# A change to a kernel

A Trainium2 kernel in raw Bass. Each change is traced through the code before it is run; then its result is given, and at the end why.

## The inputs

From the reference program:

~~~python
D_MODEL = 1024
BATCH = 1
SEQ = 256
DEPTH = 2
N_MEM = 256
D_MIX = D_MODEL
HGRN_DK = 128
HGRN_DV = 128
HGRN_WIDTH = D_MIX // 2
HGRN_HEADS = HGRN_WIDTH // HGRN_DV
HGRN_KW = HGRN_HEADS * HGRN_DK
FOX_DH = 64
FOX_WIDTH = D_MIX - HGRN_WIDTH
FOX_HEADS = FOX_WIDTH // FOX_DH
CHUNK = 64
Q_BLOCK = 128
D_FF = 2816
CROSS_HEADS = 4
CROSS_DH = D_MODEL // CROSS_HEADS
EPS = 1e-6
N_IN = 2 * HGRN_KW + 2 * HGRN_WIDTH + 3 * FOX_WIDTH + FOX_HEADS
HEAD_DIM = 64
ROPE_THETA = 500000.0
ROT_DIMS = HEAD_DIM // 4
NORM_EPS = 1e-6
MASK_BIG = 1e30
NSA_HEADS = 8
NSA_KV_GROUPS = 2
NSA_HPG = NSA_HEADS // NSA_KV_GROUPS
CMP_LEN = 32
CMP_STRIDE = 16
CMP_HIDDEN = 2 * HEAD_DIM
SEL_LEN = 64
SEL_TOPN = 16
SEL_LOCAL = 2
WIN_LEN = 512
DIL_HEADS = 8
DIL_PAIRS = ((128, 1), (512, 4), (2048, 16))
MLA_HEADS = 16
MLA_Q_RANK = 256
MLA_KV_RANK = 128
MLA_NOPE = 64
MLA_ROPE = 32
MLA_V = 64
NSA_Q_W = NSA_HEADS * HEAD_DIM
NSA_KV_W = NSA_KV_GROUPS * HEAD_DIM
NSA_GATE_W = 3 * NSA_HEADS
def setup_inputs(seed=0):
    out = dict(first_inputs(seed))
    for name, value in second_inputs(seed + 1).items():
        if name != "x":
            out[name + "_2"] = value
    return out
def setup_inputs(seed=0):
    import zlib
    import numpy as np
    out = dict(_drawn_inputs(seed))
    spreads = {}
    factors = {'cross_norm': 7.37,
     'mem_norm': 4.362,
     'ffn1_norm_2': 4.638,
     'ffn2_norm_2': 5.34,
     'mix_norm_2': 5.552,
     'nsa_cmp_pos_k_2': 8.0,
     'mla_q_norm_2': 8.0,
     'mla_kv_norm_2': 8.0,
     'final_norm_2': 8.08,
     'nsa_cmp_pos_v_2': 2.952}
    for name, (base, spread) in spreads.items():
        noise = np.random.default_rng([zlib.crc32(name.encode()), seed]).standard_normal(out[name].shape)
        drawn = base * np.exp(spread * noise) if base else spread * noise
        out[name] = jnp.asarray(drawn.astype(out[name].dtype))
    for name, factor in factors.items():
        out[name] = (out[name] * factor).astype(out[name].dtype)
    return out
~~~

## The kernel

This version passes the check below. Parts that the changes do not touch are left out, as marked.

~~~python
import numpy as np
import concourse.bass as bass
from concourse import mybir
F32 = mybir.dt.float32
ALU = mybir.AluOpType
ACTF = mybir.ActivationFunctionType
AX = mybir.AxisListType
P = 128
D = 1024
S = 256
NT = S // P
KT = D // P
DEPTH = 2
D_FF = 2816
FB = D_FF // P
EPS = 1e-6
HEADS_H, DH_H = 4, 128
HEADS_F, DH_F = 8, 64
CH = 16
BL = 64
CROSS_HEADS, CROSS_DH = 4, 256
NEG = -1e30
LN_FLOOR = 43.0
HD = 64
ROT = HD // 4
CMP_LEN, CMP_STRIDE = 32, 16
NCMP = S // CMP_STRIDE - CMP_LEN // CMP_STRIDE + 1
MLA_H, MLA_NOPE, MLA_ROPE, MLA_V = 16, 64, 32, 64
MLA_QR, MLA_KR = 256, 128
MLA_QK = MLA_NOPE + MLA_ROPE
THETA = 500000.0
DIL_PAIRS = ((128, 1), (512, 4), (2048, 16))
NSLOT = 2
SLOT = KT * 512
def shape_constants():
    f = np.float32
    q = np.arange(S)[:, None]
    k = np.arange(S)[None, :]
    causal = np.where(k <= q, 0.0, NEG).astype(f)
    count = np.zeros((S, S), int)
    for window, dil in DIL_PAIRS:
        count += (k <= q) & ((q - k) % dil == 0) & ((q - k) // dil <= window // dil)
    dilated = np.where(count > 0, np.log(np.maximum(count, 1)), NEG).astype(f)
    tiles = lambda m: np.ascontiguousarray(m.reshape(NT, P, -1).transpose(1, 0, 2))
    end = np.arange(NCMP) * CMP_STRIDE + CMP_LEN - 1
    seen = (end[None, :] <= q).astype(f)
    def rotary(rows, start, dims):
        inv = (f(THETA) ** (-np.arange(0, dims, 2, dtype=f) / f(dims))).astype(f)
        ang = np.arange(S, dtype=f)[:, None] * inv[None, :]
        cos, sin = np.ones((rows, S), f), np.zeros((rows, S), f)
        swap = np.zeros((rows, rows), f)
        half = dims // 2
        for a in start:
# ... lines 54 to 63 left out
    c2, t, s = np.meshgrid(np.arange(2), np.arange(CH), np.arange(CH), indexing="ij")
    pick = ((p[:, None] % 32 == (c2 * CH + s).reshape(1, -1)) & (s <= t).reshape(1, -1)).astype(f)
    rows = np.zeros((HEADS_F, HEADS_F, P), f)
    for h in range(HEADS_F):
        rows[h, h, :] = 1.0
    return {
        "ident": np.eye(P, dtype=f),
        "causal": tiles(causal),
        "dilated": tiles(dilated),
# ... lines 73 to 76 left out
        "pick": pick,
        "rows": rows,
    }
class Counter:
    def __init__(self, nc, name):
        self.sem = nc.alloc_semaphore(name)
        self.n = 0
    def __call__(self, instruction, by=1):
        instruction.then_inc(self.sem, by)
        self.n += by
        return (self, self.n)
    @property
    def now(self):
        return (self, self.n)
def program(nc, a, c, out):
    PE, ACT, DVE, POOL, SP = nc.tensor, nc.scalar, nc.vector, nc.gpsimd, nc.sync
    pe, act, dve, pool = (Counter(nc, n) for n in ("pe", "act", "dve", "pool"))
    ring_load = [Counter(nc, f"ring_load{s}") for s in range(NSLOT)]
    gu_load = [Counter(nc, f"gate_up_load{s}") for s in range(2)]
    dn_load = [Counter(nc, f"down_load{s}") for s in range(2)]
    misc_load = Counter(nc, "misc_load")
    stored = Counter(nc, "stored")
    counters = [pe, act, dve, pool, *ring_load, *gu_load, *dn_load, misc_load, stored]
    waited = {}
    def wait(eng, *tokens):
        for counter, value in tokens:
            key = (eng, counter)
            if value > waited.get(key, 0):
                eng.wait_ge(counter.sem, value)
                waited[key] = value
    def sb(name, shape):
        return nc.alloc_sbuf_tensor(name, shape, F32)
    psum = nc.alloc_psum_tensor("psum", [P, 8, 512], F32)
    bank_free = [[] for _ in range(8)]
    turn = [0]
    def bank():
        b = turn[0] % 8
        turn[0] += 1
        wait(PE, *bank_free[b])
        bank_free[b] = []
        return b
    x = sb("x", [P, NT, D])
    hat = sb("hat", [P, NT, D])
    hT = sb("hT", [P, KT, S])
    mem_hat = sb("mem_hat", [P, NT, D])
    ring = sb("ring", [P, NSLOT, SLOT])
    gu_w = sb("gu_w", [P, 2, 2, KT, P])
    dn_w = sb("dn_w", [P, 2, D])
    gate = sb("gate", [P, 2, S])
    hidden = sb("hidden", [P, 2, S])
    ident = sb("ident", [P, P])
    gains = sb("gains", [P, 8, DEPTH, KT])
    layer_gains = sb("layer_gains", [P, 5, KT])
    small = sb("small", [P, 16])
    lb = sb("lb", [P, DEPTH, HEADS_H])
    layer_lb = sb("layer_lb", [P, 3, HEADS_H])
    layer_out_norm = sb("layer_out_norm", [P, 1])
    fox_bias = sb("fox_bias", [HEADS_F, DEPTH])
    layer_fox_bias = sb("layer_fox_bias", [HEADS_F, 1])
    power = sb("power", [P, 8])
    ones = sb("ones", [P, 256])
    stat = sb("stat", [P, 64])
    ARENA = 28 * 1024 + 256
    arena = sb("arena", [P, ARENA])
    def carve():
        at = [0]
        def take(*shape):
            n = int(np.prod(shape))
            v = arena[:, at[0]:at[0] + n]
            at[0] += n
            assert at[0] <= ARENA, at[0]
            if len(shape) == 1:
                return v
            names = " ".join("abcd"[:len(shape)])
            return v.rearrange(f"p ({names}) -> p {names}", **dict(zip("abcd", shape)))
        take.at = at
        return take
    def bc(ap, *shape):
        while len(ap.shape) < len(shape) + 1:
            ap = ap.unsqueeze(len(ap.shape))
        return ap.to_broadcast([ap.shape[0], *shape])
    def flat(ap):
        names = " ".join("abcd"[:len(ap.shape) - 1])
        return ap.rearrange(f"p {names} -> p ({names})")
    slot_free = [[] for _ in range(NSLOT)]
    slot_turn = [0]
    def load_weights(*sources):
        s = slot_turn[0] % NSLOT
        slot_turn[0] += 1
        wait(SP, *slot_free[s])
        at, views = 0, []
        for src in sources:
            k, n = src.shape[1], src.shape[2]
            v = ring[:, s, at:at + k * n].rearrange("p (k n) -> p k n", k=k)
            at += k * n
            assert at <= SLOT
            token = ring_load[s](SP.dma_start(v, src), 16)
            views.append(v)
        return views, s, token
    def by_rows(w):
        return w.rearrange("(k p) n -> p k n", p=P)
    def inverse_rms(ss, n, dims, token):
        wait(DVE, token)
        t = dve(DVE.tensor_scalar(ss, ss, 1.0 / dims, EPS, ALU.mult, ALU.add))
        wait(POOL, t)
        return pool(POOL.tensor_tensor(ss, ss, power[0:ss.shape[0], 0:n], ALU.pow))
    def normalise(src, dst, width, *tokens):
        ss = stat[:, 0:NT]
        wait(ACT, *tokens)
        wait(DVE, *tokens)
        for i in range(NT):
            t = act(ACT.activation(dst[:, i, 0:width], src[:, i, 0:width], ACTF.Square,
                                   accum_out=stat[:, i:i + 1]))
        t = inverse_rms(ss, NT, width, t)
        wait(DVE, t)
        return [dve(DVE.tensor_scalar(dst[:, i, 0:width], src[:, i, 0:width], stat[:, i:i + 1],
                                      None, ALU.mult)) for i in range(NT)]
    def transposed(src, n, gain, dst, tokens):
        done = []
        wait(PE, *tokens)
        for k in range(n):
            b = bank()
            for i in range(NT):
                t = PE.transpose(psum[:, b, i * P:(i + 1) * P], src[:, i, k * P:(k + 1) * P], ident[:, :])
            t = pe(t)
            eng, count = (ACT, act) if k % 2 == 0 else (DVE, dve)
            wait(eng, t)
            if k % 2 == 0:
                u = act(ACT.activation(dst[:, k, :], psum[:, b, 0:S], ACTF.Copy, scale=gain(k)))
            else:
                u = dve(DVE.tensor_scalar(dst[:, k, :], psum[:, b, 0:S], gain(k), None, ALU.mult))
            bank_free[b] = [u]
            done.append(u)
        return done
    def norm_transposed(src, gain, *tokens):
        t = normalise(src, hat, D, *tokens)
        return transposed(hat, KT, gain, hT, t)
    def project_T(w, c0, m, inputs, n_k=KT, dst0=0):
        b = bank()
        for k in range(n_k):
            t = PE.matmul(psum[0:m, b, 0:S], w[:, k, c0:c0 + m], inputs[:, k, :],
                          start=(k == 0), stop=(k == n_k - 1))
        return b, pe(t)
    def project_N(w, c0, n, i, inputs, n_k=KT):
        b = bank()
        for k in range(n_k):
            t = PE.matmul(psum[:, b, 0:n], inputs[:, k, i * P:(i + 1) * P], w[:, k, c0:c0 + n],
                          start=(k == 0), stop=(k == n_k - 1))
        return b, pe(t)
    def copy_out(dst, src, b, token, eng=ACT):
        wait(eng, token)
        if eng is ACT:
            t = act(ACT.activation(dst, src, ACTF.Copy))
        else:
            t = dve(DVE.tensor_copy(dst, src))
        bank_free[b] = [t]
        return t
    def add_projection(w_src, inputs, tokens, n_k=KT):
        done = []
        for half in range(2):
            (w,), s, lt = load_weights(by_rows(w_src)[:, :, half * 512:(half + 1) * 512])
            wait(PE, lt, *tokens)
            for i in range(NT):
                b, t = project_N(w, 0, 512, i, inputs, n_k)
                wait(DVE, t)
                xs = x[:, i, half * 512:(half + 1) * 512]
                u = dve(DVE.tensor_tensor(xs, psum[:, b, :], xs, ALU.add))
                bank_free[b] = [u]
                done.append(u)
            slot_free[s] = [t]
        return done
    ffn_free = {"gu": [[], []], "dn": [[], []]}
    def ffn(wg, wu, wd, gain, *tokens):
        wgv, wuv = by_rows(wg), by_rows(wu)
        ACC, GU = (0, 1, 2, 3), (4, 5)
        def load_gate_up(b, s):
            gu_load[s](SP.dma_start(gu_w[:, s, 0, :, :], wgv[:, :, b * P:(b + 1) * P] if isinstance(b, int)
                                    else wgv[:, :, bass.ds(b * P, P)]), 16)
            gu_load[s](SP.dma_start(gu_w[:, s, 1, :, :], wuv[:, :, b * P:(b + 1) * P] if isinstance(b, int)
                                    else wuv[:, :, bass.ds(b * P, P)]), 16)
        def load_down(b, s):
            dn_load[s](SP.dma_start(dn_w[:, s, :], wd[b * P:(b + 1) * P, :] if isinstance(b, int)
                                    else wd[bass.ds(b * P, P), :]), 16)
        for s in range(2):
            wait(SP, *ffn_free["gu"][s])
            load_gate_up(s, s)
            wait(SP, *ffn_free["dn"][s])
            load_down(s, s)
        ht = norm_transposed(x, gain, *tokens)
        wait(PE, *ht)
        for b in range(8):
            wait(PE, *bank_free[b])
            bank_free[b] = []
        pe0, act0, dve0 = pe.n, act.n, dve.n
        gu0 = [gu_load[s].n - 32 for s in range(2)]
        dn0 = [dn_load[s].n - 16 for s in range(2)]
        def gate_up(s):
            for j in range(2):
                for k in range(KT):
                    t = PE.matmul(psum[:, GU[s], j * S:(j + 1) * S], gu_w[:, s, j, k, :], hT[:, k, :],
                                  start=(k == 0), stop=(k == KT - 1))
            pe(t)
        def activate(s):
            act(ACT.activation(gate[:, s, :], psum[:, GU[s], 0:S], ACTF.Silu))
        def combine(s):
            dve(DVE.tensor_tensor(hidden[:, s, :], gate[:, s, :], psum[:, GU[s], S:2 * S], ALU.mult))
        def down(s, first=False, last=False):
            for i in range(NT):
                for half in range(2):
                    t = PE.matmul(psum[:, ACC[2 * i + half], :], hidden[:, s, i * P:(i + 1) * P],
                                  dn_w[:, s, half * 512:(half + 1) * 512], start=first, stop=last,
                                  skip_group_check=True)
            pe(t)
        for s in range(2):
            PE.wait_ge(gu_load[s].sem, gu0[s] + 32)
            gate_up(s)
            ACT.wait_ge(pe.sem, pe0 + s + 1)
            activate(s)
            DVE.wait_ge(act.sem, act0 + s + 1)
            combine(s)
        PE.wait_ge(dve.sem, dve0 + 1)
        PE.wait_ge(dn_load[0].sem, dn0[0] + 16)
        down(0, first=True)
        n_iter = (FB - 2) // 2
        with nc.Fori(0, n_iter) as i:
            for s in range(2):
                SP.wait_ge(pe.sem, i * 4 + (pe0 + 1 + s))
                load_gate_up(i * 2 + (2 + s), s)
                SP.wait_ge(pe.sem, i * 4 + (pe0 + 3 + 2 * s))
                load_down(i * 2 + (2 + s), s)
                PE.wait_ge(gu_load[s].sem, i * 32 + (gu0[s] + 64))
                PE.wait_ge(dve.sem, i * 2 + (dve0 + 1 + s))
                gate_up(s)
                PE.wait_ge(dve.sem, i * 2 + (dve0 + 2 + s))
                PE.wait_ge(dn_load[1 - s].sem, i * 16 + (dn0[1 - s] + (32 if s else 16)))
                down(1 - s)
                ACT.wait_ge(pe.sem, i * 4 + (pe0 + 4 + 2 * s))
                ACT.wait_ge(dve.sem, i * 2 + (dve0 + 1 + s))
                activate(s)
                DVE.wait_ge(act.sem, i * 2 + (act0 + 3 + s))
                DVE.wait_ge(pe.sem, i * 4 + (pe0 + 3 + 2 * s))
                combine(s)
        pe.n, act.n, dve.n = pe0 + 3 + 4 * n_iter, act0 + 2 + 2 * n_iter, dve0 + 2 + 2 * n_iter
        for s in range(2):
            gu_load[s].n = gu0[s] + 32 * (1 + n_iter)
            dn_load[s].n = dn0[s] + 16 * (1 + n_iter)
        PE.wait_ge(dve.sem, dve.n)
        PE.wait_ge(dn_load[1].sem, dn_load[1].n)
        down(1, last=True)
        for s in range(2):
            ffn_free["gu"][s] = ffn_free["dn"][s] = [pe.now]
        done = []
        DVE.wait_ge(pe.sem, pe.n)
        for i in range(NT):
            for half in range(2):
                xs = x[:, i, half * 512:(half + 1) * 512]
                u = dve(DVE.scalar_tensor_tensor(xs, psum[:, ACC[2 * i + half], :], 0.5, xs, ALU.mult, ALU.add))
                bank_free[ACC[2 * i + half]] = [u]
                done.append(u)
        for b in GU:
            bank_free[b] = [dve.now, act.now]
        return done
    def attention(units, take, causal=True):
        NB = 3
        segs = [(0, P), (P, S)] if causal else [(0, S), (S, S)]
        width = segs[-1][0] + segs[-1][1]
        score = take(2, 512)
        prob = take(NB, 512)
        probT = take(NB, 512)
        mx, nb, sums, inv = (take(NB, NT) for _ in range(4))
        state = [dict() for _ in units]
        free = {"score": [[]] * 2, "prob": [[]] * NB, "probT": [[]] * NB}
        def softmax(n):
            u, st, r = units[n], state[n], n % NB
            if "before" in u:
                u["before"]()
            b = bank()
            wait(PE, *u.get("tokens", []))
            for i, (at, w) in enumerate(segs):
                parts = [(q[:, i * P:(i + 1) * P], k[:, 0:w]) for q, k in u["qk"]]
                parts += [(l, rr[:, 0:w]) for l, rr in u.get("extra", [])]
                for j, (l, rr) in enumerate(parts):
                    t = PE.matmul(psum[:, b, at:at + w], l, rr, start=(j == 0), stop=(j == len(parts) - 1),
                                  skip_group_check=True)
            t = pe(t)
            wait(DVE, t, *free["score"][n % 2], *free["prob"][r])
            if causal:
                src = score[:, n % 2, :]
                for i, (at, w) in enumerate(segs):
                    t = dve(DVE.tensor_tensor_reduce(src[:, at:at + w], psum[:, b, at:at + w], u["mask"][:, i, 0:w],
                                                     u["scale"], NEG, ALU.add, ALU.max, mx[:, r, i:i + 1]))
                bank_free[b] = [t]
                scale = 1.0
            else:
                src = psum[:, b, :]
                t = dve(DVE.tensor_reduce(mx[:, r, :], src.rearrange("p (i k) -> p i k", i=NT), AX.X, ALU.max))
                scale = u["scale"]
            wait(DVE, t)
            t = dve(DVE.tensor_scalar(nb[:, r, :], mx[:, r, :], -scale, None, ALU.mult))
            wait(ACT, t)
            for i, (at, w) in enumerate(segs):
                t = act(ACT.activation(prob[:, r, at:at + w], src[:, at:at + w], ACTF.Exp, bias=nb[:, r, i:i + 1],
                                       scale=scale, accum_out=sums[:, r, i:i + 1]))
            if not causal:
                bank_free[b] = [t]
            free["score"][n % 2] = [t]
            wait(DVE, t)
            t = dve(DVE.reciprocal(inv[:, r, :], sums[:, r, :]))
            wait(DVE, t)
            if "gate" in u:
                t = dve(DVE.tensor_tensor(inv[:, r, :], inv[:, r, :], u["gate"], ALU.mult))
                wait(DVE, t)
            for i, (at, w) in enumerate(segs):
                t = dve(DVE.tensor_scalar(prob[:, r, at:at + w], prob[:, r, at:at + w], inv[:, r, i:i + 1],
                                          None, ALU.mult))
            st["prob"] = t
        def transpose(n):
            st, r = state[n], n % NB
            b = bank()
            wait(PE, st["prob"])
            for i, (at, w) in enumerate(segs):
                for kt in range(w // P):
                    o = i * P if kt == 0 else (S if causal else S + i * P)
                    t = PE.transpose(psum[:, b, o:o + P], prob[:, r, at + kt * P:at + (kt + 1) * P], ident[:, :])
            t = pe(t)
            free["prob"][r] = [t]
            wait(ACT, *free["probT"][r])
            st["probT"] = copy_out(probT[:, r, 0:width], psum[:, b, 0:width], b, t)
        def weigh(n):
            u, st, r = units[n], state[n], n % NB
            wait(PE, st["probT"])
            t = u["pv"](probT[:, r, :])
            free["probT"][r] = [t]
# ... lines 410 to 416 left out
    def pair_outputs(outT, tokens_out, tile0=0):
        open_bank = {}
        def pv(h, v, probT, first=True, last=True, more=()):
            j, r = h // 2, (h % 2) * HD
            if j not in open_bank:
                open_bank[j] = bank()
            o = psum[r:r + HD, open_bank[j], 0:S]
            parts = [(v(0), probT[:, 0:S], o), (v(1), probT[:, S:S + P], o[:, P:S])]
            parts += [(l, rr, o) for l, rr in more]
            for n, (l, rr, oo) in enumerate(parts):
                t = PE.matmul(oo, l, rr, start=(first and n == 0), stop=(last and n == len(parts) - 1),
                              skip_group_check=True)
            t = pe(t)
            if last and h % 2 == 1:
                tokens_out.append(copy_out(outT[:, tile0 + j, :], psum[:, open_bank[j], 0:S], open_bank[j], t, DVE))
            return t
        return pv
    def hybrid_mixer(l, tokens):
        take = carve()
        w_in = by_rows(a["w_in"][l])
        head = lambda: take(HEADS_H, S)
        q, k, t1, t2, q1, q2 = (head() for _ in range(6))
        early = take(4 * HEADS_H * S)
# ... lines 440 to 442 left out
        g0 = take(HEADS_H, S + 1)
        k1_at = take.at[0]
        k1 = take(HEADS_H, S // BL, BL // CH, BL)
        take(32)
# ... lines 447 to 454 left out
        pick = take(512)
        rows = take(HEADS_F, P)
        mask = take(NT, S)
        oT = hat[:, :, :].rearrange("p i (k n) -> p (i k) n", k=4)
        fz, fu, fc = t1[0:HEADS_F, 0, :], t1[0:HEADS_F, 1, :], take(S)[0:HEADS_F, :]
        fm = take(S)[0:HEADS_F, :]
        wait(SP, pe.now, act.now, dve.now, pool.now)
        wait(ACT, pe.now, dve.now, pool.now)
        ld = misc_load(SP.dma_start(pick, c["pick"]), 16)
        ld = misc_load(SP.dma_start(rows[0:HEADS_F], c["rows"]), 16)
        ld = misc_load(SP.dma_start(mask, c["causal"]), 16)
        wait(POOL, pe.now, act.now, dve.now)
        for v in (k1, diag, aT):
            zero = pool(POOL.memset(v, 0.0))
        zero = pool(POOL.memset(g0[:, :, 0:1], 0.0))
        ht = norm_transposed(x, lambda kt: layer_gains[:, 1, kt:kt + 1], *tokens)
        wait(PE, *ht)
        wait(ACT, *ht)
        for part, dst in ((0, q), (1, z)):
            (w,), s, lt = load_weights(w_in[:, :, part * 512:(part + 1) * 512])
            wait(PE, lt)
            for h in range(HEADS_H):
                b, t = project_T(w, h * P, P, hT)
                wait(ACT, t)
                e = act(ACT.activation(dst[:, h, :], psum[:, b, 0:S], ACTF.Silu if part == 0 else ACTF.Copy))
                bank_free[b] = [e]
            slot_free[s] = [t]
        z_ready = e
        lbv, oml, lb0 = (bc(layer_lb[:, j, :], HEADS_H, S) for j in range(3))
        def V(ins, *need):
            return dve(ins)
        side = []
        tok = {}
        def gates():
            wait(ACT, z_ready)
            t = act(ACT.activation(flat(u), flat(z), ACTF.Abs))
            wait(ACT, t)
            tu = act(ACT.activation(flat(u), flat(u), ACTF.Exp, scale=-1.0))
            wait(DVE, z_ready)
            dve(DVE.tensor_scalar(flat(m), flat(z), 0.0, None, ALU.is_ge))
            wait(DVE, tu)
            dve(DVE.tensor_scalar(flat(d), flat(u), 1.0, None, ALU.add))
            wait(DVE, dve.now)
            dve(DVE.scalar_tensor_tensor(flat(t1), flat(u), -1.0, flat(m), ALU.add, ALU.mult))
# ... lines 499 to 503 left out
        def log_forget():
            wait(ACT, dve.now)
            tl = act(ACT.activation(flat(q1), flat(d), ACTF.Ln))
            wait(DVE, dve.now)
            dve(DVE.tensor_scalar(flat(u), flat(u), float(np.exp(-LN_FLOOR)), None, ALU.max))
            dve(DVE.tensor_scalar(flat(q2), flat(z), LN_FLOOR, 0.0, ALU.add, ALU.min))
            wait(DVE, dve.now)
# ... lines 511 to 514 left out
            wait(DVE, dve.now)
            dve(DVE.tensor_tensor(flat(t1), flat(u), flat(t1), ALU.subtract))
            wait(DVE, dve.now)
            t = dve(DVE.tensor_tensor(t1, t1, lbv, ALU.add))
            wait(ACT, t)
            t = act(ACT.activation(flat(t2), flat(t1), ACTF.Ln))
            wait(DVE, tl)
            dve(DVE.tensor_tensor(flat(q2), flat(q2), flat(q1), ALU.subtract))
            wait(DVE, t, dve.now)
            dve(DVE.tensor_tensor(flat(t2), flat(t2), flat(q2), ALU.add))
            wait(DVE, dve.now, zero)
            for h in range(HEADS_H):
                tok["g"] = dve(DVE.tensor_tensor_scan(g0[:, h, 1:S + 1], ones[:, 0:S], t2[:, h, :], 0.0,
                                                      ALU.mult, ALU.add))
        def decayed():
            wait(DVE, tok["g"])
            for dst, n in ((q1, CH), (q2, BL)):
                v4 = lambda ap: ap.rearrange("p h (c t) -> p h c t", t=n)
                dve(DVE.tensor_tensor(v4(dst), v4(g0[:, :, 1:S + 1]),
                                      bc(g0[:, :, 0:S:n], HEADS_H, S // n, n), ALU.subtract))
                wait(ACT, dve.now)
                act(ACT.activation(flat(dst), flat(dst), ACTF.Exp))
            gk = g0[:, :, 1:S + 1].rearrange("p h (c s) -> p h c s", s=BL)
            kk = k.rearrange("p h (c s) -> p h c s", s=BL)
            for I in range(1, BL // CH):
                n = CH * I
                dve(DVE.tensor_tensor(k1[:, :, :, I, 0:n], bc(g0[:, :, n:S:BL], HEADS_H, S // BL, n),
                                      gk[:, :, :, 0:n], ALU.subtract))
                wait(ACT, dve.now)
                for h in range(HEADS_H):
                    act(ACT.activation(k1[:, h, :, I, 0:n], k1[:, h, :, I, 0:n], ACTF.Exp))
            at = 0
            for cc in range(1, S // BL):
                n = BL * cc
                dve(DVE.tensor_tensor(k2[:, :, at:at + n], bc(g0[:, :, n:n + 1].rearrange("p h o -> p (h o)"), HEADS_H, n),
                                      g0[:, :, 1:n + 1], ALU.subtract))
                at += n
            wait(ACT, dve.now)
            act(ACT.activation(flat(k2), flat(k2), ACTF.Exp))
            wait(DVE, act.now)
            dve(DVE.tensor_tensor(flat(q1), flat(q1), flat(q), ALU.mult))
            dve(DVE.tensor_tensor(flat(q2), flat(q2), flat(q), ALU.mult))
            for I in range(1, BL // CH):
                n = CH * I
                dve(DVE.tensor_tensor(k1[:, :, :, I, 0:n], k1[:, :, :, I, 0:n], kk[:, :, :, 0:n], ALU.mult))
            at = 0
            for cc in range(1, S // BL):
                n = BL * cc
                tok["k"] = dve(DVE.tensor_tensor(k2[:, :, at:at + n], k2[:, :, at:at + n], k[:, :, 0:n], ALU.mult))
                at += n
        xd_free = [[]]
        dg_free = [[], []]
        def diagonal(h):
            n = S // CH
            g3 = g0[:, h, 1:S + 1].rearrange("p (c t) -> p c t", t=CH)
            over_s = lambda ap: bc(ap, n, CH, CH)
            over_t = lambda ap: ap.unsqueeze(2).to_broadcast([P, n, CH, CH])
            wait(DVE, tok["g"], *xd_free[0])
# ... lines 573 to 594 left out
            xd_free[0] = [t]
            wait(DVE, dve.now, zero, *dg_free[h % 2])
            dv = diag[:, h % 2, :].rearrange("p (T n) -> p T n", T=NT)
            for j in range(4):
# ... lines 599 to 601 left out
        at_free = [[], []]
        def linear_head(h, dt, vh_ready):
            b = bank()
            wait(PE, tok["k"])
# ... lines 606 to 621 left out
            t = pe(t)
            wait(DVE, t, dt, zero, *at_free[h % 2])
            dst, dg = aT[:, h % 2, :], diag[:, h % 2, :]
            for cs in (slice(BL, S), slice(S + BL, S + P)):
# ... lines 626 to 668 left out
        bank_free[b] = [tz]
# ... lines 670 to 672 left out
        act(ACT.activation(fu, fu, ACTF.Exp, scale=-1.0))
        wait(ACT, act.now)
        act(ACT.activation(fu, fu, ACTF.Ln, bias=1.0))
# ... lines 676 to 700 left out
        for h in range(HEADS_F):
            r = slice((h % 2) * HD, (h % 2) * HD + HD)
            units.append(dict(
                qk=[(qf[r, h // 2, :], kf[r, h // 2, :])],
                extra=[(rows[0:HEADS_F, h, :], fm)],
                mask=mask, scale=float(DH_F) ** -0.5, tokens=[fox_c, parts["fk"], parts["fq"], ld],
                pv=lambda pT, h=h: (wait(PE, parts["fv"]), pv(h, lambda kt: vf[:, kt, h * HD:(h + 1) * HD], pT))[1]))
        room = carve()
        room.at[0] = k1_at
        attention(units, room)
        return add_projection(a["w_out"][l], oT, done + fox_done)
    def cross_attention(l, tokens):
        take = carve()
        memT, qT, kT, oT = (take(KT, S) for _ in range(4))
        vm = take(NT, D)
        wait(PE, pe.now, act.now, dve.now, pool.now)
        mt = transposed(mem_hat, KT, lambda kt: layer_gains[:, 3, kt:kt + 1], memT, [dve.now, act.now])
        wait(PE, *mt)
        def features(name, inputs, dst):
            for half in range(2):
                (w,), s, lt = load_weights(by_rows(a[name][l])[:, :, half * 512:(half + 1) * 512])
                wait(PE, lt)
                for j in range(4):
                    b, t = project_T(w, j * P, P, inputs)
                    e = copy_out(dst[:, half * 4 + j, :], psum[:, b, 0:S], b, t)
                slot_free[s] = [t]
            return e
        kt_ready = features("cross_wk", memT, kT)
        for half in range(2):
# ... lines 730 to 735 left out
        ht = norm_transposed(x, lambda kt: layer_gains[:, 2, kt:kt + 1], *tokens)
        wait(PE, *ht)
        q_ready = features("cross_wq", hT, qT)
        done = []
        def pv(pT, h):
            b = bank()
            wait(PE, v_ready)
            for j in range(2):
                for kt in range(NT):
                    f0 = h * CROSS_DH + j * P
                    t = PE.matmul(psum[:, b, j * S:(j + 1) * S], vm[:, kt, f0:f0 + P], pT[:, kt * S:(kt + 1) * S],
                                  start=(kt == 0), stop=(kt == 1), skip_group_check=True)
            t = pe(t)
            done.append(copy_out(flat(oT[:, 2 * h:2 * h + 2, :]), psum[:, b, :], b, t, DVE))
            return t
# ... lines 751 to 753 left out
        attention(units, take, causal=False)
        return add_projection(a["cross_wo"][l], oT, done)
    def rotate(dst, src, rows, cos, sin, swap, tmp, b, token, *need):
        wait(ACT, token, *need)
        raw = act(ACT.activation(tmp[0:rows, 0, :], src, ACTF.Copy))
        bank_free[b] = [raw]
# ... lines 760 to 764 left out
        bank_free[b2] = [dve.now]
        dve(DVE.tensor_tensor(dst, tmp[0:rows, 0, :], cos, ALU.mult))
        wait(DVE, dve.now)
        return dve(DVE.tensor_tensor(dst, dst, tmp[0:rows, 1, :], ALU.add))
    def even_mixer(tokens, gain):
        take = carve()
        w_in = by_rows(a["ev_w_in_2"][0])
# ... lines 772 to 791 left out
        oT = hat[:, :, :].rearrange("p i (k n) -> p (i k) n", k=4)
        wait(SP, pe.now, act.now, dve.now, pool.now)
        for dst, src in ((cos, c["cos_p"]), (sin, c["sin_p"]), (swap, c["swap_p"]), (causal, c["causal"]),
                         (dilated, c["dilated"]), (seen, c["seen"]), (unseen, c["unseen"]),
                         (w2[:, 0, :], a["nsa_cmp_k_w2_2"][0]), (w2[:, 1, :], a["nsa_cmp_v_w2_2"][0])):
            ld = misc_load(SP.dma_start(dst, src), 16)
        for j, name in enumerate(("nsa_cmp_pos_k_2", "nsa_cmp_pos_v_2")):
            for half in range(2):
                ld = misc_load(SP.dma_start(posr[0:CMP_LEN, j, half * HD:(half + 1) * HD], a[name][0]), 16)
        wait(ACT, pe.now, dve.now, pool.now)
        ht = norm_transposed(x, gain, *tokens)
        wait(PE, *ht)
        wait(PE, ld)
        wait(DVE, ld)
# ... lines 806 to 811 left out
        def rotated(w, c0, dst):
            b, t = project_T(w, c0, P, hT)
            r = tmp_turn[0] % 3
            tmp_turn[0] += 1
            e = rotate(dst, psum[:, b, 0:S], P, cos, sin, swap, tmp[r], b, t, *tmp_free[r])
            tmp_free[r] = [e]
            return t, e
        def doubled(dst, src, tok):
            wait(DVE, tok)
            for g in range(2):
                for half in range(2):
                    t = dve(DVE.tensor_copy(dst[half * HD:(half + 1) * HD, g, :], src[g * HD:(g + 1) * HD, :]))
            return t
# ... lines 825 to 886 left out
        for half in range(2):
            t = dve(DVE.tensor_copy(flat(kcd[half * HD:(half + 1) * HD, :, :]), psum[0:HD, b, 0:2 * NCMP]))
        bank_free[b] = [t]
# ... lines 890 to 897 left out
        scale = float(HD) ** -0.5
# ... lines 899 to 970 left out
        for h in range(8):
            r = slice((h % 2) * HD, (h % 2) * HD + HD)
            units.append(dict(
                qk=[(qb_[r, h // 2, :], kb_[r, h // 2, :])], mask=dilated, scale=scale, tokens=[qb_ready],
                pv=lambda pT, h=h: (wait(PE, vb_ready),
                                    pv_b(h, lambda kt: vb[:, kt, h * HD:(h + 1) * HD], pT))[1]))
        attention_masks(units, dilated, scale)
        attention(units, take)
        return add_projection(a["ev_w_out_2"][0], oT, done)
    def attention_masks(units, dilated, scale):
        wait(DVE, dve.now)
        t = dve(DVE.tensor_scalar(flat(dilated), flat(dilated), 1.0 / scale, None, ALU.mult))
        wait(DVE, t)
    def mla_mixer(tokens, gain):
        take = carve()
# ... lines 986 to 993 left out
        NQ = 4
# ... lines 995 to 997 left out
        rows = MLA_QK
        wait(SP, pe.now, act.now, dve.now, pool.now)
        for dst, src in ((cos[0:rows], c["cos_m"]), (sin[0:rows], c["sin_m"]), (swap[0:rows], c["swap_m"]),
                         (mask, c["causal"])):
            ld = misc_load(SP.dma_start(dst, src), 16)
        wait(ACT, pe.now, dve.now, pool.now)
        wait(POOL, pe.now, act.now, dve.now)
        zero = pool(POOL.memset(kr_n, 0.0))
        ht = norm_transposed(x, gain, *tokens)
        wait(PE, *ht)
        wait(DVE, ld)
        (w,), s, lt = load_weights(by_rows(a["mla_w_in_2"][0]))
# ... lines 1010 to 1027 left out
        ct = transposed(ch, 3, lambda kt: small[:, 10 + kt:11 + kt], cT, [t])
        wait(DVE, zero, e)
        for i in range(NT):
            t = dve(DVE.tensor_copy(kr_n[:, i, MLA_NOPE:MLA_QK], cn[:, i, 384:416]))
# ... lines 1032 to 1040 left out
        for half in range(2):
# ... lines 1042 to 1051 left out
        scale = float(MLA_QK) ** -0.5
        def make(h):
            r = h % NQ
            unit = dict(qk=[(qh[0:rows, r, :], kh[0:rows, r, :])], mask=mask, scale=scale, tokens=[])
            def before():
                b, t = project_T(wq, h * MLA_QK, MLA_QK, cT, n_k=2)
                wait(DVE, *qk_free[r])
# ... lines 1059 to 1070 left out
            def weigh(pT):
                wait(PE, v_ready)
                t = pv(h, lambda kt: vn[:, kt, h * HD:(h + 1) * HD], pT)
                qk_free[r] = [t]
                return t
# ... lines 1076 to 1078 left out
        return add_projection(a["mla_w_out_2"][0], oT, done)
    def final_norm(w, dst, tokens):
        take = carve()
        wide = take(D)
        wait(SP, pe.now, act.now, dve.now, pool.now)
        ld = misc_load(SP.dma_start(wide, w.unsqueeze(0).to_broadcast([P, D])), 16)
        t = normalise(x, hat, D, *tokens)
        wait(DVE, *t, ld)
        return [dve(DVE.tensor_tensor(dst[:, i, :], hat[:, i, :], wide, ALU.mult)) for i in range(NT)]
# ... lines 1088 to 1133 left out
    first, last = counters[0].sem.num, counters[-1].sem.num
    assert last - first == len(counters) - 1
    def restart():
        nc.all_engine_barrier(sems_to_clear=range(first, last + 1))
        waited.clear()
        for counter in counters:
            counter.n = 0
        for lst in (bank_free, slot_free, ffn_free["gu"], ffn_free["dn"]):
            for n in range(len(lst)):
                lst[n] = []
    wait(SP, pe.now, act.now, dve.now, pool.now)
    restart()
    with nc.Fori(0, DEPTH) as l:
# ... lines 1147 to 1157 left out
        t = ffn(a["ffn2_w_gate"][l], a["ffn2_w_up"][l], a["ffn2_w_down"][l],
                lambda kt: layer_gains[:, 4, kt:kt + 1], *t)
        wait(SP, *t, pe.now, act.now, dve.now, pool.now)
        restart()
    t = final_norm(a["final_norm"], x, [])
# ... lines 1163 to 1171 left out
def kernel(**inputs):
# ... lines 1173 to 1176 left out
    for group, given, names in ((ins, inputs, "in"), (consts, shape_constants(), "const")):
        for name in given:
            v = np.ascontiguousarray(given[name])
            arrays[f"{names}_{name}"] = v
            group[name] = nc.dram_tensor(f"{names}_{name}", v.shape, mybir.dt.from_np(v.dtype), kind="ExternalInput").ap()
    out = nc.dram_tensor("out", (1, S, D), F32, kind="ExternalOutput").ap()
# ... lines 1183 to 1186 left out
~~~

## The check

Each version is built for the chip and then run in the instruction-level simulator with its race detector on. The run must end, and the outputs must be finite and agree with the reference within bounds. A version can fail by a data race, a semaphore race, a deadlock, NaN or inf, wrong values, a read of memory that it has not written, or a refusal by the build. The simulator fills memory that was never written with NaN and refuses most reads of bytes that still belong to an earlier tile.

## Change 1, to the kernel above

~~~diff
--- before.py
+++ after.py
@@ -2,6 +2,7 @@
 import concourse.bass as bass
 from concourse import mybir
 F32 = mybir.dt.float32
+F32R = mybir.dt.float32r
 ALU = mybir.AluOpType
 ACTF = mybir.ActivationFunctionType
 AX = mybir.AxisListType
@@ -137,8 +138,10 @@
     ones = sb("ones", [P, 256])
     stat = sb("stat", [P, 64])
     ARENA = 28 * 1024 + 256
-    arena = sb("arena", [P, ARENA])
-    def carve():
+    arena_at = (nc.sbuf_base + 31) // 32 * 32
+    arena = nc.alloc_sbuf_tensor_at("arena", [P, ARENA], F32, offset=arena_at)
+    arena_r = nc.alloc_sbuf_tensor_at("arena_r", [P, ARENA], F32R, offset=arena_at)
+    def carve(arena=arena):
         at = [0]
         def take(*shape):
             n = int(np.prod(shape))
@@ -249,82 +252,157 @@
     def ffn(wg, wu, wd, gain, *tokens):
         wgv, wuv = by_rows(wg), by_rows(wu)
         ACC, GU = (0, 1, 2, 3), (4, 5)
+        take = carve(arena_r)
+        gu_hi, gu_lo = take(2, 2, KT * P), take(2, 2, KT * P)
+        dn_hi, dn_lo = take(2, D), take(2, D)
+        hid_hi, hid_lo = take(2, S), take(2, S)
+        hT_hi, hT_lo = take(KT, S), take(KT, S)
+        def block(v, b):
+            return v[:, :, bass.ds(b * P, P)] if not isinstance(b, int) else v[:, :, b * P:(b + 1) * P]
         def load_gate_up(b, s):
-            gu_load[s](SP.dma_start(gu_w[:, s, 0, :, :], wgv[:, :, b * P:(b + 1) * P] if isinstance(b, int)
-                                    else wgv[:, :, bass.ds(b * P, P)]), 16)
-            gu_load[s](SP.dma_start(gu_w[:, s, 1, :, :], wuv[:, :, b * P:(b + 1) * P] if isinstance(b, int)
-                                    else wuv[:, :, bass.ds(b * P, P)]), 16)
+            gu_load[s](SP.dma_start(gu_w[:, s, 0, :, :], block(wgv, b)), 16)
+            gu_load[s](SP.dma_start(gu_w[:, s, 1, :, :], block(wuv, b)), 16)
         def load_down(b, s):
-            dn_load[s](SP.dma_start(dn_w[:, s, :], wd[b * P:(b + 1) * P, :] if isinstance(b, int)
-                                    else wd[bass.ds(b * P, P), :]), 16)
+            rows = wd[b * P:(b + 1) * P, :] if isinstance(b, int) else wd[bass.ds(b * P, P), :]
+            dn_load[s](SP.dma_start(dn_w[:, s, :], rows), 16)
+        def hi_gu(s, j):
+            act(ACT.activation(gu_hi[:, s, j, :], flat(gu_w[:, s, j, :, :]), ACTF.Copy))
+        def lo_gu(s, j):
+            dve(DVE.tensor_tensor(gu_lo[:, s, j, :], flat(gu_w[:, s, j, :, :]), gu_hi[:, s, j, :].bitcast(F32),
+                                  ALU.subtract))
+        def hi_dn(s):
+            act(ACT.activation(dn_hi[:, s, :], dn_w[:, s, :], ACTF.Copy))
+        def lo_dn(s):
+            dve(DVE.tensor_tensor(dn_lo[:, s, :], dn_w[:, s, :], dn_hi[:, s, :].bitcast(F32), ALU.subtract))
+        def gate_up(s):
+            for j in range(2):
+                for k in range(KT):
+                    w = slice(k * P, (k + 1) * P)
+                    for n, (l, r) in enumerate(((gu_hi, hT_hi), (gu_hi, hT_lo), (gu_lo, hT_hi))):
+                        t = PE.matmul(psum[:, GU[s], j * S:(j + 1) * S], l[:, s, j, w], r[:, k, :],
+                                      start=(k == 0 and n == 0), stop=(k == KT - 1 and n == 2))
+            pe(t)
+        def activate(s):
+            act(ACT.activation(gate[:, s, :], psum[:, GU[s], 0:S], ACTF.Silu))
+        def combine(s):
+            dve(DVE.tensor_tensor(hidden[:, s, :], gate[:, s, :], psum[:, GU[s], S:2 * S], ALU.mult))
+        def hi_hid(s):
+            act(ACT.activation(hid_hi[:, s, :], hidden[:, s, :], ACTF.Copy))
+        def lo_hid(s):
+            dve(DVE.tensor_tensor(hid_lo[:, s, :], hidden[:, s, :], hid_hi[:, s, :].bitcast(F32), ALU.subtract))
+        def down(s, first=False, last=False):
+            for i in range(NT):
+                for n, (l, r) in enumerate(((hid_hi, dn_hi), (hid_hi, dn_lo), (hid_lo, dn_hi))):
+                    for half in range(2):
+                        t = PE.matmul(psum[:, ACC[2 * i + half], :], l[:, s, i * P:(i + 1) * P],
+                                      r[:, s, half * 512:(half + 1) * 512], start=(first and n == 0),
+                                      stop=(last and n == 2), skip_group_check=True)
+            pe(t)
         for s in range(2):
             wait(SP, *ffn_free["gu"][s])
             load_gate_up(s, s)
             wait(SP, *ffn_free["dn"][s])
             load_down(s, s)
-        ht = norm_transposed(x, gain, *tokens)
+        gu0 = [gu_load[s].n - 32 for s in range(2)]
+        dn0 = [dn_load[s].n - 16 for s in range(2)]
+        ht = normalise(x, hat, D, *tokens)
+        wait(ACT, pe.now, dve.now, pool.now)
         wait(PE, *ht)
+        for k in range(KT):
+            b = bank()
+            for i in range(NT):
+                t = PE.transpose(psum[:, b, i * P:(i + 1) * P], hat[:, i, k * P:(k + 1) * P], ident[:, :])
+            t = pe(t)
+            wait(ACT, t)
+            t = act(ACT.activation(hT_hi[:, k, :], psum[:, b, 0:S], ACTF.Copy, scale=gain(k)))
+            wait(DVE, t)
+            t = dve(DVE.scalar_tensor_tensor(hT_lo[:, k, :], psum[:, b, 0:S], gain(k), hT_hi[:, k, :].bitcast(F32),
+                                             ALU.mult, ALU.subtract))
+            bank_free[b] = [t]
+        for s in range(2):
+            wait(ACT, (gu_load[s], gu0[s] + 32))
+            for j in range(2):
+                hi_gu(s, j)
+                wait(DVE, act.now)
+                lo_gu(s, j)
+            wait(SP, dve.now)
+            load_gate_up(2 + s, s)
+            if s == 0:
+                first_block = dve.now
+                wait(ACT, (dn_load[0], dn0[0] + 16))
+                hi_dn(0)
+                wait(DVE, act.now)
+                lo_dn(0)
+                wait(SP, dve.now)
+                load_down(2, 0)
+        wait(PE, t, first_block)
         for b in range(8):
             wait(PE, *bank_free[b])
             bank_free[b] = []
         pe0, act0, dve0 = pe.n, act.n, dve.n
-        gu0 = [gu_load[s].n - 32 for s in range(2)]
-        dn0 = [dn_load[s].n - 16 for s in range(2)]
-        def gate_up(s):
-            for j in range(2):
-                for k in range(KT):
-                    t = PE.matmul(psum[:, GU[s], j * S:(j + 1) * S], gu_w[:, s, j, k, :], hT[:, k, :],
-                                  start=(k == 0), stop=(k == KT - 1))
-            pe(t)
-        def activate(s):
-            act(ACT.activation(gate[:, s, :], psum[:, GU[s], 0:S], ACTF.Silu))
-        def combine(s):
-            dve(DVE.tensor_tensor(hidden[:, s, :], gate[:, s, :], psum[:, GU[s], S:2 * S], ALU.mult))
-        def down(s, first=False, last=False):
-            for i in range(NT):
-                for half in range(2):
-                    t = PE.matmul(psum[:, ACC[2 * i + half], :], hidden[:, s, i * P:(i + 1) * P],
-                                  dn_w[:, s, half * 512:(half + 1) * 512], start=first, stop=last,
-                                  skip_group_check=True)
-            pe(t)
-        for s in range(2):
-            PE.wait_ge(gu_load[s].sem, gu0[s] + 32)
+        def unit(b, s, at, static=None):
+            n = static
+            has = lambda m: n is None or n + m < FB
+            last_of = lambda counter, zero, m: at(5, zero + m) if n is None else counter.n
+            if n is None or n >= 2:
+                PE.wait_ge(dve.sem, at(5, dve0 - 10 + 4))
+            elif n == 1:
+                wait(PE, second_block)
             gate_up(s)
-            ACT.wait_ge(pe.sem, pe0 + s + 1)
+            if n is None or n >= 1:
+                PE.wait_ge(dve.sem, at(5, dve0 - 5 + 3))
+                down(1 - s, first=(n == 1))
+            ACT.wait_ge(pe.sem, pe0 + 1 if n == 0 else at(2, pe0))
+            if n is None or n >= 2:
+                ACT.wait_ge(dve.sem, at(5, dve0 - 10 + 1))
             activate(s)
-            DVE.wait_ge(act.sem, act0 + s + 1)
+            DVE.wait_ge(act.sem, last_of(act, act0, 1))
             combine(s)
-        PE.wait_ge(dve.sem, dve0 + 1)
-        PE.wait_ge(dn_load[0].sem, dn0[0] + 16)
-        down(0, first=True)
-        n_iter = (FB - 2) // 2
+            combined = last_of(dve, dve0, 1)
+            if has(2):
+                ACT.wait_ge(gu_load[s].sem, at(16, gu0[s] + (64 - 16 * s)))
+                hi_gu(s, 0)
+                DVE.wait_ge(act.sem, last_of(act, act0, 2))
+                lo_gu(s, 0)
+            ACT.wait_ge(dve.sem, combined)
+            hi_hid(s)
+            DVE.wait_ge(act.sem, last_of(act, act0, 3))
+            lo_hid(s)
+            if has(2):
+                hi_gu(s, 1)
+                DVE.wait_ge(act.sem, last_of(act, act0, 4))
+                lo_gu(s, 1)
+            if has(1):
+                ACT.wait_ge(dn_load[1 - s].sem, at(8, dn0[1 - s] + (16 if s == 0 else 24)))
+                if n is None or n >= 1:
+                    ACT.wait_ge(pe.sem, at(2, pe0 + 1))
+                hi_dn(1 - s)
+                DVE.wait_ge(act.sem, last_of(act, act0, 5))
+                lo_dn(1 - s)
+            if has(4):
+                SP.wait_ge(dve.sem, at(5, dve0 + 4))
+                load_gate_up(b + 4, s)
+            if has(3):
+                SP.wait_ge(dve.sem, at(5, dve0 + 5))
+                load_down(b + 3, 1 - s)
+        def whole(b):
+            unit(b, b % 2, lambda n, m: n * b + m, static=b)
+        second_block = (dve, dve0)
+        whole(0)
+        whole(1)
+        n_iter = (FB - 6) // 2
+        before = [(k, k.n) for k in (pe, act, dve, *gu_load, *dn_load)]
         with nc.Fori(0, n_iter) as i:
             for s in range(2):
-                SP.wait_ge(pe.sem, i * 4 + (pe0 + 1 + s))
-                load_gate_up(i * 2 + (2 + s), s)
-                SP.wait_ge(pe.sem, i * 4 + (pe0 + 3 + 2 * s))
-                load_down(i * 2 + (2 + s), s)
-                PE.wait_ge(gu_load[s].sem, i * 32 + (gu0[s] + 64))
-                PE.wait_ge(dve.sem, i * 2 + (dve0 + 1 + s))
-                gate_up(s)
-                PE.wait_ge(dve.sem, i * 2 + (dve0 + 2 + s))
-                PE.wait_ge(dn_load[1 - s].sem, i * 16 + (dn0[1 - s] + (32 if s else 16)))
-                down(1 - s)
-                ACT.wait_ge(pe.sem, i * 4 + (pe0 + 4 + 2 * s))
-                ACT.wait_ge(dve.sem, i * 2 + (dve0 + 1 + s))
-                activate(s)
-                DVE.wait_ge(act.sem, i * 2 + (act0 + 3 + s))
-                DVE.wait_ge(pe.sem, i * 4 + (pe0 + 3 + 2 * s))
-                combine(s)
-        pe.n, act.n, dve.n = pe0 + 3 + 4 * n_iter, act0 + 2 + 2 * n_iter, dve0 + 2 + 2 * n_iter
-        for s in range(2):
-            gu_load[s].n = gu0[s] + 32 * (1 + n_iter)
-            dn_load[s].n = dn0[s] + 16 * (1 + n_iter)
+                unit(i * 2 + (2 + s), s, lambda n, m, s=s: i * (2 * n) + (n * (2 + s) + m))
+        for k, n in before:
+            k.n = n + (k.n - n) * n_iter
+        for b in range(FB - 4, FB):
+            whole(b)
         PE.wait_ge(dve.sem, dve.n)
-        PE.wait_ge(dn_load[1].sem, dn_load[1].n)
         down(1, last=True)
         for s in range(2):
-            ffn_free["gu"][s] = ffn_free["dn"][s] = [pe.now]
+            ffn_free["gu"][s] = ffn_free["dn"][s] = [dve.now]
         done = []
         DVE.wait_ge(pe.sem, pe.n)
         for i in range(NT):
~~~

### Trace

**Step 1. Inventory.**
- Header: adds `F32R`.
- Allocation: `arena` moves to `alloc_sbuf_tensor_at` at `arena_at`; `arena_r` is an F32R name for the same bytes; `carve` takes the tensor as an argument.
- `ffn` carve: `gu_hi/lo`, `dn_hi/lo`, `hid_hi/lo`, `hT_hi/lo` in `arena_r`.
- Helpers: `block`, `hi_*` on ACT, `lo_*` on DVE, three-product `gate_up` (banks 4, 5) and `down` (banks 0 to 3).
- Prologue: own transposes into `hT_hi/lo`, conversion of gate/up blocks 0 and 1 and down block 0, and early reloads.
- Steady part: `unit`, blocks 0 and 1 static, 2 to 17 in `Fori`, 18 to 21 static.
- Tail: `ffn_free` becomes `[dve.now]`.

**Step 2. Space.** Does the arena still fit?
- The printed tensors before it hold four times 2048 = 8192 floats, ring 8192, gu_w 4096, dn_w 2048, gate and hidden 1024, ident 128, gains 128, and 408 in the small ones: 24216 floats, 96864 bytes.
- Rounding the small ones to 32 bytes adds 96. The arena is 28928 floats, 115712 bytes. The sum is 212672 of about 212800.
- `arena_r` names the same offset and needs no new bytes. Any allocation in the left-out lines after `arena` cannot be judged.
- The ffn carve takes 8192 + 4096 + 1024 + 4096 = 17408 floats, under `ARENA`.

**Step 3. Arena ownership.** Can the first writes meet the mixer's readers?
- `wait(ACT, pe.now, dve.now, pool.now)` precedes the first ACT write of `hT_hi`. Each DVE write of a `lo` buffer waits on an ACT token issued after that, so DVE inherits the order.
- The mixers' DMA loads were awaited by their consumers, as in `wait(PE, ld)`.
- Later phases start with waits such as `wait(SP, pe.now, act.now, dve.now, pool.now)` or, in `cross_attention`, `wait(PE, pe.now, ...)` before the transposes that feed ACT and DVE. Closed for the printed users.

**Step 4. Operands.**
- Both matmul operands are F32R, written by instructions with F32R output; the output is fp32 PSUM, 256 or 512 columns, at most one bank.
- The DVE subtraction reads `hi` through `.bitcast(F32)`. In `hT_lo` only one tensor input is PSUM; `gain(k)` is a pointer scalar.
- All operands start at partition 0, so no quadrants differ. No GpSimd or DMA touches PSUM.
- The Trainium skill does not state the rounding of F32R. Algebraically hi·hi + hi·lo + lo·hi drops only lo·lo, a second-order term.

**Step 5. Prologue.**
- Each transpose bank is read by ACT after PE, then by DVE after ACT; `bank_free[b] = [t]` holds the DVE token.
- `gu0` is taken after the first loads, so `gu0[s] + 32` is both DMAs of block s. SP waits for `dve.now` before blocks 2 and 3 overwrite `gu_w`; the DVE read follows the ACT read.
- Down block 0 waits for `dn0[0] + 16`, then block 2 is loaded. Block 1 stays staged.
- `t` is not rebound by the helpers, and `wait(PE, t, first_block)` covers hT, gate/up 0 and down 0. `dve0` covers gate/up 1 and is waited as `second_block`.

**Step 6. Counts.** A full unit b has ACT: activate, gu0, hid, gu1, dn = 5b+1 to 5b+5. DVE has combine, lo gu0, lo hid, lo gu1, lo dn, the same numbers. PE has `gate_up` at 2b and `down(b-1)` at 2b+1; unit 0 has only 1.
- b=0: ACT waits pe0+1, correct.
- b=1: gate_up waits `second_block`; down(0) waits dve 3, lo hid of unit 0.
- b=10: gate_up waits 5·8+4 = 44, lo gu1 of unit 8, which converted block 10. Down waits 48, lo hid of unit 9; down block 9 was finished at 45.
- The dynamic `at` gives `i*(2*n) + n*(2+s) + m`: for i=4, s=0 this is n·10+m, matching.

**Step 7. Loads.**
- Gate/up wait, minus gu0: b=0 64, b=1 16+48 = 64, b=2 96, b=3 96, b=17 272+48 = 320. Each is the full count of block b+2's two DMAs, never a partial total.
- Down wait: b=0 16 (slot 1, block 1), b=1 8+24 = 32 (slot 0, block 2), b=2 32 (slot 1, block 3), b=3 48 (slot 0, block 4).
- The next DMA into a slot is issued only after DVE 5b+4 or 5b+5, when the previous count was consumed. Two generations on a semaphore therefore do not mix.

**Step 8. Overwrites in a middle unit.**
- `gu_hi[s]`: PE gate_up(b) was awaited by ACT at 2b. The older DVE read at 5(b-2)+4 precedes the `combined` value 5(b-1)+1 that ACT awaited in the previous unit.
- `hid_hi[s]`: down(b-2) is 2b-1, below 2b. `dn_hi[1-s]`: down(b-1) is 2b+1, awaited explicitly for n≥1; unit 0 has no earlier matmul on slot 1.
- Each `lo` write waits for its `hi`, after ACT's PE wait. The removed direct `DVE.wait_ge(pe.sem, ...)` is replaced by that chain.
- `gate[s]` waits 5(b-2)+1. `hidden[s]` is rewritten after lo hid of b-2, which waited for hi hid.
- Banks 4 and 5 are rewritten only after 5(b-2)+4, beyond activate and combine.
- Unit 0 overwrites `gu_hi[0]` while PE had waited `first_block`, so the prologue's DVE read is ordered too.

**Step 9. End.** Could short units make a wait unreachable?
- Units 18 and 19 have five DVE operations, ending at 100. Unit 20 has combine 101, lo hid 102, lo dn 103. Unit 21 has 104, 105.
- Down(20) in unit 21 waits 5·20+3 = 103. That is lo dn rather than lo hid, but it needs only pe 41, down(19), already earlier on PE. It is a longer wait, not a cycle.
- Static waits use `counter.n`, so DVE in 20 and 21 waits the actual ACT values. The final down waits 105.
- Unit 17 loads gate/up 21 and unit 18 loads down 21; unit 20 converts it. The loop has (22-6)/2 = 8 trips, and `k.n = n + (k.n - n) * n_iter` scales the traced trip correctly.

**Step 10. Accumulation.** `start=(first and n == 0)` reaches each of the four banks once, in unit 1, and `None == 1` is false in the loop. In `gate_up`, j=1 starts after j=0 is complete, so clearing the bits of its bank loses no partial sum. The stop is on the last product.

**Step 11. Exit.** The final adds wait for `pe.n`. `ffn_free` as `dve.now` covers every read of `gu_w` and `dn_w`, since PE no longer reads them. All load increments have been awaited before `restart()`.

**Step 12. Weighing.** No step found a fault. The riskiest access is ACT overwriting `dn_hi[1-s]` while down(b-1) may read it; `ACT.wait_ge(pe.sem, at(2, pe0 + 1))` closes it. Remaining doubt lies in builder acceptance of the aliased F32R allocation and in unseen allocations. The forecast is a pass.

Verdict before the run: it passes the check (chance of passing: 83 in 100).

### Result

The version passed the check.

## Why change 1 passed

A near version deadlocked:

~~~text
DeadlockException: Deadlock detected!
simulate(): machine quiescent with 36 timeline(s) still parked — deadlock:
  core 0 I-1084: parked on SemWait { wait: SyncWait { sync_type: semaphore, id: 101, ant_name: Some("act"), wait_mode: sem_ge_imm, wait_value: Some(121), wait_reg: None }, receive_overhead_ns: 7 }
  core 0 I-1086: parked on SemWait { wait: SyncWait { sync_type: semaphore, id: 102, ant_name: Some("dve"), wait_mode: sem_ge_imm, wait_value: Some(128), wait_reg: None }, receive_overhead_ns: 8 }
[cut]
~~~

From that version to this one:

~~~diff
--- before.py
+++ after.py
@@ -344,4 +344,5 @@
             n = static
             has = lambda m: n is None or n + m < FB
+            last_of = lambda counter, zero, m: at(5, zero + m) if n is None else counter.n
             if n is None or n >= 2:
                 PE.wait_ge(dve.sem, at(5, dve0 - 10 + 4))
@@ -356,18 +357,19 @@
                 ACT.wait_ge(dve.sem, at(5, dve0 - 10 + 1))
             activate(s)
-            DVE.wait_ge(act.sem, at(5, act0 + 1))
+            DVE.wait_ge(act.sem, last_of(act, act0, 1))
             combine(s)
+            combined = last_of(dve, dve0, 1)
             if has(2):
                 ACT.wait_ge(gu_load[s].sem, at(16, gu0[s] + (64 - 16 * s)))
                 hi_gu(s, 0)
-                DVE.wait_ge(act.sem, at(5, act0 + 2))
+                DVE.wait_ge(act.sem, last_of(act, act0, 2))
                 lo_gu(s, 0)
-            ACT.wait_ge(dve.sem, at(5, dve0 + 1))
+            ACT.wait_ge(dve.sem, combined)
             hi_hid(s)
-            DVE.wait_ge(act.sem, at(5, act0 + 3) if has(2) else (act.sem, act.n)[1])
+            DVE.wait_ge(act.sem, last_of(act, act0, 3))
             lo_hid(s)
             if has(2):
                 hi_gu(s, 1)
-                DVE.wait_ge(act.sem, at(5, act0 + 4))
+                DVE.wait_ge(act.sem, last_of(act, act0, 4))
                 lo_gu(s, 1)
             if has(1):
@@ -376,5 +378,5 @@
                     ACT.wait_ge(pe.sem, at(2, pe0 + 1))
                 hi_dn(1 - s)
-                DVE.wait_ge(act.sem, at(5, act0 + 5) if has(2) else (act.sem, act.n)[1])
+                DVE.wait_ge(act.sem, last_of(act, act0, 5))
                 lo_dn(1 - s)
             if has(4):
~~~

The fragile place is the short tail. Unit 20 has `has(2)` false, so it makes three ACT and three DVE operations (101 to 103). Unit 21 makes two of each (104 and 105). The five-per-unit formula gives 5·21+1 = 106 for unit 21's first operation. `last_of = lambda counter, zero, m: at(5, zero + m) if n is None else counter.n` reads the traced count in static units instead. `DVE.wait_ge(act.sem, last_of(act, act0, 1))` then waits for 104, and `combined` holds the DVE's 104.

The near version used `at(5, act0 + 1)` and `at(5, dve0 + 1)` there. By the printed code `act0` is 2 Squares + 8 + 4 + 1 = 15, if the left-out lines add no ACT increment. That gives 121, the message's value for `act`. After activate the semaphore stands at 119, so DVE parks before combine. ACT then parks on `dve` at 128, which is `dve0` + 106 if `dve0` is 22; six of those increments would be in left-out lines. Each waits for the other. The message does not name the unit, but the numbers fit unit 21, and its two waits are the only ones whose values the differing lines change. The rule is in the code: a wait may not ask for more increments than can come before it.

On a chip. No chip run of this version is shown, and a pass in the simulator leaves that open.

The trace in hindsight. The forecast was right. Step 9 decided it: it counts units 20 and 21 operation by operation, ending at 103 and 105, and notes "Static waits use `counter.n`". Those are the lines the near version lacked. Steps 6 to 8 recount correctly, as does the space sum in step 2. One statement in step 5 is false: `first_block = dve.now` is taken before `hi_dn(0)` and `lo_dn(0)`, so `wait(PE, t, first_block)` does not cover down block 0. That does no harm, because `down(0)` runs in unit 1, after `wait(PE, second_block)` at `dve0` and the wait for lo hid of unit 0, and both come after `lo_dn(0)`. The trace ranks the `dn_hi[1-s]` overwrite as riskiest and does not say that the formula would ask for 106 in unit 21, though step 9's counts show it. The pass settles the doubt about builder acceptance of the aliased F32R tensor and about unseen allocations; it also shows the split products within bounds on these inputs. Step 3 rested partly on left-out mixer lines.

To carry over. When a pipelined loop's semaphore targets come from a fixed number of operations per unit, and peeled tail units skip some, recount each tail unit and compare every wait with the increments that can precede it.
